# A change to a kernel

A Trainium2 kernel in Tile for eight cores. Each change is traced through the code before it is run; then its result is given, and at the end why.

## The inputs

From the reference program:

~~~python
D_MODEL = 1024
BATCH = 1
SEQ = 1024
DEPTH = 1
DEC_BATCH = 1
DEC_SEQ = 1024
PAST_LEN = 128
HEAD_DIM = 64
A_GROUPS = ((128, 1), (512, 4), (2048, 16))
A_HEADS_PER_GROUP = 4
A_HEADS = A_HEADS_PER_GROUP * len(A_GROUPS)
A_WIDTH = A_HEADS * HEAD_DIM
A_OUT = A_HEADS_PER_GROUP * HEAD_DIM
A_QBLOCK = 64
B_HEADS = 8
B_WIDTH = B_HEADS * HEAD_DIM
GRID_W = 64
NA_ROWS = 8
NA_COLS = 16
NA_QROWS = 8
NA_QCOLS = 16
ROPE_THETA = 500000.0
ROPE_DIMS = HEAD_DIM // 4
D_FF = 4 * D_MODEL
IN_COLS = 3 * A_WIDTH + 3 * B_WIDTH + 2 * D_MODEL
LN_EPS = 1e-5
DEEPNORM_ALPHA = (2.0 * DEPTH) ** 0.25
DEEPNORM_BETA = (8.0 * DEPTH) ** -0.25
NEG_INF = -1e30
kernel_name = "hybrid_dilated_neighbourhood_encoder"
_drawn_inputs = setup_float32
def setup_float32(seed: int = 0) -> dict:
    key = jax.random.key(0)
    ks = jax.random.split(key, 16)
    def nrm(k, shape, scale):
        return jax.random.normal(k, shape, jnp.float32) * scale
    return {
        'x_prompt': nrm(ks[0], (BATCH, SEQ, D_MODEL), 1.0),
        'x_sample': nrm(ks[1], (DEC_BATCH, DEC_SEQ, D_MODEL), 1.0),
        'w_in': nrm(ks[2], (DEPTH, D_MODEL, IN_COLS), D_MODEL ** -0.5),
        'b_gate': nrm(ks[3], (DEPTH, 2, D_MODEL), 0.1),
        'w_branch_a': nrm(ks[4], (DEPTH, A_OUT, D_MODEL), A_OUT ** -0.5),
        'w_branch_b': nrm(ks[5], (DEPTH, B_WIDTH, D_MODEL), B_WIDTH ** -0.5),
        'w_out': nrm(ks[6], (DEPTH, D_MODEL, D_MODEL), DEEPNORM_BETA * D_MODEL ** -0.5),
        'rel_pos_bias': nrm(ks[7], (DEPTH, B_HEADS, 2 * NA_ROWS - 1, 2 * NA_COLS - 1), 0.1),
        'ln1_g': 1.0 + nrm(ks[8], (DEPTH, D_MODEL), 0.02),
        'ln1_b': nrm(ks[9], (DEPTH, D_MODEL), 0.02),
        'w_ff1': nrm(ks[10], (DEPTH, D_MODEL, D_FF), D_MODEL ** -0.5),
        'b_ff1': nrm(ks[11], (DEPTH, D_FF), 0.02),
        'w_ff2': nrm(ks[12], (DEPTH, D_FF, D_MODEL), DEEPNORM_BETA * D_FF ** -0.5),
        'b_ff2': nrm(ks[13], (DEPTH, D_MODEL), 0.02),
        'ln2_g': 1.0 + nrm(ks[14], (DEPTH, D_MODEL), 0.02),
        'ln2_b': nrm(ks[15], (DEPTH, D_MODEL), 0.02),
    }
def setup_float32(seed=0):
    import zlib
    import numpy as np
    out = dict(_drawn_inputs(seed))
    spreads = {}
    factors = {'b_gate': 25.655,
     'rel_pos_bias': 8.0,
     'ln1_g': 7.681,
     'ln1_b': 7.326,
     'b_ff1': 19.572,
     'b_ff2': 120.487,
     'ln2_g': 24.19,
     'ln2_b': 23.892}
    for name, (base, spread) in spreads.items():
        noise = np.random.default_rng([zlib.crc32(name.encode()), seed]).standard_normal(out[name].shape)
        drawn = base * np.exp(spread * noise) if base else spread * noise
        out[name] = jnp.asarray(drawn.astype(out[name].dtype))
    for name, factor in factors.items():
        out[name] = (out[name] * factor).astype(out[name].dtype)
    return out
def setup_inputs():
    return {k: jnp.asarray(v).astype(jnp.bfloat16) for k, v in setup_float32(0).items()}
~~~

## The kernel

This version passes the check below.

~~~python
import numpy as np
import concourse.bass as bass
from concourse import mybir
from concourse.kernels.custom_comms.operand import get_peer_info
from concourse.libnrt import PhysicalAddress, logical_to_physical_core_id
BF = mybir.dt.bfloat16
F32 = mybir.dt.float32
ACT = mybir.ActivationFunctionType
ALU = mybir.AluOpType
NEG = -1e30
ALPHA = 2.0 ** 0.25
EPS = 1e-5
RG = [list(range(8))]
PW = 48
FA = 102
def input_shard_spec():
    return {}
def _np_bf16(a):
    import ml_dtypes
    return np.ascontiguousarray(np.asarray(a, dtype=np.float32).astype(ml_dtypes.bfloat16))
CCOLS = [(0, 23), (8, 31), (24, 31), (40, 24)]
CLO = [8, 0, 0, 0]
def _consts():
    half = 8
    inv = 500000.0 ** (-np.arange(half, dtype=np.float64) / half)
    ang = np.arange(1024, dtype=np.float64)[None, :] * inv[:, None]
    C = np.ones((128, 1024))
    S = np.zeros((128, 1024))
    for b in (0, 64):
        C[b:b + 8] = np.cos(ang)
        C[b + 8:b + 16] = np.cos(ang)
        S[b:b + 8] = -np.sin(ang)
        S[b + 8:b + 16] = np.sin(ang)
    rope = np.concatenate([C, S], 1)
    ident = np.eye(128)
    R = np.zeros((128, 128))
    for b in (0, 64):
        for i in range(8):
            R[b + i + 8, b + i] = 1
            R[b + i, b + i + 8] = 1
    p = np.arange(128)[:, None]
    kk = np.arange(256)[None, :]
    m0 = np.where(np.abs(kk - 64 - p) <= 64, 0, NEG)
    m1a = np.where(np.abs(kk - p) <= 64, 0, NEG)
    m1b = np.where(np.abs(kk - 128 - p) <= 64, 0, NEG)
    k1 = np.arange(128)[None, :]
    m2 = np.where((k1 % 2) == (p % 2), 0, NEG)
    small = np.concatenate([ident, R, m0, m1a, m1b, m2, ident[::-1]], 1)
    mb = []
    for Rr in range(2):
        for Cc in range(4):
            r = 8 * Rr + p // 16
            c = 16 * Cc + p % 16
            c0, n = CCOLS[Cc]
            kr = (4 * Rr + np.arange(12))[None, :, None]
            kc = (c0 + np.arange(n))[None, None, :]
            wr = np.clip(r - 4, 0, 8)[:, :, None]
            wc = np.clip(c - 8, 0, 48)[:, :, None]
            ok = (kr >= wr) & (kr < wr + 8) & (kc >= wc) & (kc < wc + 16)
            mb.append(np.where(ok, 0, NEG).reshape(128, -1))
    maskb = np.concatenate(mb, 1)
    return _np_bf16(rope), _np_bf16(small), _np_bf16(maskb)
def kernel(tc, ins, outs):
    nc = tc.nc
    rope_c, small_c, maskb_c = _consts()
    rope_d = nc.inline_tensor(rope_c, name="rope_c")
    small_d = nc.inline_tensor(small_c, name="small_c")
    maskb_d = nc.inline_tensor(maskb_c, name="maskb_c")
    TB = maskb_c.shape[1]
    pid = nc.partition_id()
    j = pid % 4
    win = ins["w_in"][0].rearrange("(k p) f -> p k f", p=128)
    stgA = nc.dram_tensor("stgA", [1024, FA], F32)
    stgB = nc.dram_tensor("stgB", [1024, 128], BF)
    rbA = nc.dram_tensor("rbA", [8, 128, FA], F32)
    rbB = nc.dram_tensor("rbB", [8, 128, 128], BF)
    vbd = nc.dram_tensor("vbd", [1024, 128], BF)
    rpbd = nc.dram_tensor("rpbd", [2, 24 * PW], BF)
    from contextlib import ExitStack
    es = ExitStack()
    with es:
        P = es.enter_context(tc.tile_pool(name="persist", bufs=1))
        PS = es.enter_context(tc.tile_pool(name="ps", bufs=1, space=bass.MemoryType.PSUM))
        def ps_mm(shape, dt=F32):
            return PS.tile(shape, dt, tag="mm", name="mm", bufs=2)
        def ps_s(shape, dt=F32):
            return PS.tile(shape, dt, tag="s", name="s", bufs=3)
        def ps_t(shape, dt=BF):
            return PS.tile(shape, dt, tag="t", name="t", bufs=2)
        def ps_v(shape, dt=F32):
            return PS.tile(shape, dt, tag="v", name="v", bufs=1)
        small = P.tile([128, 1280], BF, name="small")
        xown = P.tile([128, 2, 1024], BF, name="xown")
        vecs = P.tile([128, 64], F32, name="vecs")
        hb = P.tile([128, 16], F32, name="hb")
        x1T = P.tile([128, 8, 256], BF, name="x1T")
        halfc = P.tile([128, 1], F32, name="halfc")
        ident = small[:, 0:128]
        Rm = small[:, 128:256]
        m0 = small[:, 256:512]
        m1 = [small[:, 512:768], small[:, 768:1024]]
        m2 = small[:, 1024:1152]
        J = small[:, 1152:1280]
        M = es.enter_context(tc.tile_pool(name="mid", bufs=1))
        KB = 1024
        wout = M.tile([128, 8, 1024], BF, name="wout", offset=0)
        mergedT = M.tile([128, 8, 256], BF, name="mergedT", offset=16 * KB)
        wbr = M.tile([128, 6, 1024], BF, name="wbr", offset=20 * KB)
        attnT = M.tile([128, 6, 256], BF, name="attnT", offset=32 * KB)
        sg = M.tile([128, 8, 512], BF, name="sg", offset=35 * KB)
        E = ExitStack()
        EP = E.enter_context(tc.tile_pool(name="early", bufs=1))
        WX = E.enter_context(tc.tile_pool(name="wgx", bufs=1))
        E1 = ExitStack()
        EA = E1.enter_context(tc.tile_pool(name="early1", bufs=1, side="right"))
        xs = WX.tile([128, 8, 1024], BF, name="xs", offset=0)
        xT = EA.tile([128, 8, 1024], BF, name="xT")
        wqkv = EA.tile([128, 8, 960], BF, name="wqkv")
        rope = EA.tile([128, 2048], BF, name="rope")
        maskb = EA.tile([128, TB], BF, name="maskb")
        Eb = EA.tile([128, 2, 16 * PW], BF, name="Eb")
        Er = EA.tile([128, 2, 16 * PW], BF, name="Er")
        rp = EA.tile([2, 24, PW], BF, name="rp")
        vBn = EA.tile([128, 8, 128], BF, name="vBn")
        xoT = EP.tile([128, 8, 256], BF, name="xoT")
        Tb = EP.tile([128, 2, TB], BF, name="Tb")
        vecr = EP.tile([64, 128], BF, name="vecr")
        q01 = EP.tile([128, 1024], BF, name="q01")
        k01 = EP.tile([128, 1024], BF, name="k01")
        q2 = EP.tile([64, 1024], BF, name="q2")
        k2 = EP.tile([64, 1024], BF, name="k2")
        qB = EP.tile([128, 1024], BF, name="qB")
        kB = EP.tile([128, 1024], BF, name="kB")
        vg0 = EP.tile([128, 9, 64], BF, name="vg0")
        vg1 = EP.tile([128, 8, 64], BF, name="vg1")
        vg2 = EP.tile([128, 8, 64], BF, name="vg2")
        vB = EP.tile([128, 16, 128], BF, name="vB")
        oA = [EP.tile([128, 8, 34], F32, name=f"oA{g}") for g in range(3)]
        oB = EP.tile([128, 8, 128], BF, name="oB")
        rA = EP.tile([128, 8, FA], F32, name="rA")
        rB = EP.tile([128, 8, 128], BF, name="rB")
        def et(shape, dt, tag, bufs=2):
            return EP.tile(shape, dt, tag=tag, name=tag, bufs=bufs)
        es.enter_context(tc.manual_schedule(engines={mybir.EngineType.SP, mybir.EngineType.PE}))
        nc.vector.memset(rp[:], 0.0)
        nc.scalar.dma_start(rp[:, 4:19, 8:39], ins["rel_pos_bias"][0, bass.ds(j * 2, 2), :, :])
        nc.scalar.dma_start(rpbd[:, :], rp[:].rearrange("h a b -> h (a b)"))
        for h in range(2):
            src = bass.AP(rpbd, h * 24 * PW, [[PW, 8], [1, 16], [1, 16 * PW]])
            nc.scalar.dma_start(Er[:, h, :], src)
        if True:
            def ldx(t):
                sl = slice(t * 256, (t + 1) * 256)
                nc.sync.dma_start(xs[:, 2 * t:2 * t + 2, :], ins["x_prompt"][0, sl, :].rearrange("(a p) f -> p a f", p=128),
                                  cond=pid < 4)
                nc.gpsimd.dma_start(xs[:, 2 * t:2 * t + 2, :], ins["x_sample"][0, sl, :].rearrange("(a p) f -> p a f", p=128),
                                    cond=pid > 3)
            def ldq(a, off, n, step, w):
                for i in range(n):
                    nc.sync.dma_start(wqkv[:, :, a + i * w:a + (i + 1) * w], win[:, :, bass.ds(j * w + off + i * step, w)])
            nc.sync.dma_start(small[:, 0:256], small_d[:, 0:256])
            nc.sync.dma_start(rope[:], rope_d[:, :])
            ldx(0)
            ldx(1)
            ldq(0, 0, 2, 256, 64)
            ldq(128, 768, 2, 256, 64)
            ldx(2)
            ldx(3)
            ldq(256, 512, 2, 768, 64)
            ldq(640, 1536, 3, 256, 64)
            nc.sync.dma_start(small[:, 256:1280], small_d[:, 256:1280])
            ldq(384, 2304, 2, 512, 128)
            ldq(832, 3328, 1, 512, 128)
            nc.sync.dma_start(xown[:, 0, :], ins["x_prompt"][0, bass.ds(pid * 128, 128), :])
            nc.sync.dma_start(xown[:, 1, :], ins["x_sample"][0, bass.ds(pid * 128, 128), :])
            nc.sync.dma_start(vecr[0:16, :], ins["b_gate"][0].rearrange("g (k p) -> (g k) p", p=128))
            nc.sync.dma_start(vecr[16:24, :], ins["ln1_g"][0].rearrange("(k p) -> k p", p=128))
            nc.sync.dma_start(vecr[24:32, :], ins["ln1_b"][0].rearrange("(k p) -> k p", p=128))
            nc.sync.dma_start(vecr[32:64, :], ins["b_ff1"][0].rearrange("(k p) -> k p", p=128))
            nc.sync.dma_start(maskb[:], maskb_d[:, :])
            wg = [WX.tile([128, 2048], BF, name=f"wg{k}", offset=k * 4 * KB) for k in range(8)]
            for k in range(8):
                nc.sync.dma_start(wg[k][:], win[:, k, 3840:5888])
            nc.sync.dma_start(wbr[:, 0:2, :], ins["w_branch_a"][0].rearrange("(k p) f -> p k f", p=128))
            nc.sync.dma_start(wbr[:, 2:6, :], ins["w_branch_b"][0].rearrange("(k p) f -> p k f", p=128))
            nc.sync.dma_start(wout[:], ins["w_out"][0].rearrange("(k p) f -> p k f", p=128))
        cp = [nc.vector.tensor_copy, nc.scalar.copy]
        def xtr(t):
            pts = [ps_mm([128, 4, 128], BF), ps_t([128, 4, 128], BF)]
            for hh in range(2):
                for k in range(4):
                    kk = 4 * hh + k
                    nc.tensor.transpose(pts[hh][:, k, :], xs[:, t, kk * 128:(kk + 1) * 128], ident)
                cp[hh](xT[:, 4 * hh:4 * hh + 4, t * 128:(t + 1) * 128], pts[hh][:])
        def proj1(a, evac, hf):
            ps = ps_mm([128, 512])
            for k in range(8):
                nc.tensor.matmul(ps[:], wqkv[:, k, a:a + 128], xT[:, k, hf * 512:(hf + 1) * 512],
                                 start=(k == 0), stop=(k == 7))
                if k == 4:
                    flush()
            evac(ps, hf)
        pend = []
        def flush():
            while pend:
                pend.pop(0)[1]()
        def rope_evac(dsts):
            def f(ps, hf):
                sl = slice(hf * 512, (hf + 1) * 512)
                raw = EA.tile([128, 512], BF, tag="raw", name="raw", bufs=2)
                nc.scalar.copy(raw[:], ps[:])
                pend.append([0, lambda: rest(raw, hf, sl)])
            def rest(raw, hf, sl):
                rot = ps_s([128, 512])
                nc.tensor.matmul(rot[:], Rm, raw[:], start=True, stop=True)
                t1 = EA.tile([128, 512], BF, tag="t1", name="t1", bufs=2)
                nc.vector.tensor_mul(t1[:], raw[:], rope[:, hf * 512:(hf + 1) * 512])
                t2 = EA.tile([128, 512], BF, tag="t2", name="t2", bufs=2)
                nc.vector.tensor_mul(t2[:], rot[:], rope[:, 1024 + hf * 512:1024 + (hf + 1) * 512])
                for (p0, n, dst) in dsts:
                    nc.vector.tensor_add(dst[0:n, sl], t1[p0:p0 + n, :], t2[p0:p0 + n, :])
            return f
        def copy_evac(dst, eng):
            def f(ps, hf):
                eng(dst[:, hf * 512:(hf + 1) * 512], ps[:])
            return f
        for hf in range(2):
            for t in range(4 * hf, 4 * hf + 4):
                xtr(t)
                if t == 4:
                    flush()
            proj1(0, rope_evac([(0, 128, q01)]), hf)
            proj1(128, rope_evac([(0, 128, k01)]), hf)
        def vchunk(ps_ap, lhs, a, n):
            for k in range(8):
                nc.tensor.matmul(ps_ap, lhs(k), wqkv[:, k, a:a + n], start=(k == 0), stop=(k == 7))
        psv = ps_mm([128, 8, 64])
        for i in range(1, 8):
            o = 64 + 128 * (i - 1)
            vchunk(psv[:, i, :], lambda k: xT[:, k, o:o + 128], 640, 64)
            if i == 4:
                flush()
        nc.vector.tensor_copy(vg0[:, 1:8, :], psv[:, 1:8, :])
        psv = ps_mm([64, 2, 64])
        for i, o in ((0, 0), (1, 960)):
            vchunk(psv[:, i, :], lambda k: xT[:, k, o:o + 64], 640, 64)
        nc.vector.tensor_copy(vg0[0:64, 0:9:8, :], psv[:])
        def f_v(dst, view, a):
            psv = ps_mm([128, 8, 64])
            for i in range(8):
                for k in range(8):
                    nc.tensor.matmul(psv[:, i, :], view(i, k), wqkv[:, k, a:a + 64], start=(k == 0), stop=(k == 7))
                    if k % 4 == 3:
                        yield 140
            nc.vector.tensor_copy(dst[:], psv[:])
        def f_proj(a, evac):
            for hf in range(2):
                ps = ps_mm([128, 512])
                for k in range(8):
                    nc.tensor.matmul(ps[:], wqkv[:, k, a:a + 128], xT[:, k, hf * 512:(hf + 1) * 512],
                                     start=(k == 0), stop=(k == 7))
                    yield 263
                evac(ps, hf)
        def q_evac(ps, hf):
            for Cc in range(4):
                nc.scalar.copy(qB[:, (hf * 4 + Cc) * 128:(hf * 4 + Cc + 1) * 128].rearrange("p (r c) -> p r c", c=16),
                               ps[:].rearrange("p (r c) -> p r c", c=64)[:, :, 16 * Cc:16 * Cc + 16])
        def f_vB():
            for hf in range(2):
                psv = ps_mm([128, 4, 128])
                for t in range(4):
                    for k in range(8):
                        nc.tensor.matmul(psv[:, t, :], xT[:, k, (hf * 4 + t) * 128:(hf * 4 + t + 1) * 128],
                                         wqkv[:, k, 832:960], start=(k == 0), stop=(k == 7))
                        if k % 4 == 3:
                            yield 280
                nc.vector.tensor_copy(vBn[:, hf * 4:hf * 4 + 4, :], psv[:])
            nc.sync.dma_start(vbd[:, :].rearrange("(t p) f -> p t f", p=128), vBn[:])
            for half in range(4):
                for Cc in range(4):
                    c0, n = CCOLS[Cc]
                    nc.sync.dma_start(vB[0:4 * n, half * 4 + Cc, :],
                                      vbd[:, :].rearrange("(r c) f -> r c f", c=64)[4 * half:4 * half + 4, c0:c0 + n, :])
        offs = {}
        off = 0
        for Rr in range(2):
            for Cc in range(4):
                offs[(Rr, Cc)] = off
                off += 12 * CCOLS[Cc][1]
        def f_bias():
            for h in range(2):
                for q in range(2):
                    ps = ps_mm([128, 8 * PW])
                    nc.tensor.matmul(ps[:], J, Er[:, h, q * 8 * PW:(q + 1) * 8 * PW], start=True, stop=True)
                    nc.scalar.mul(Eb[:, h, q * 8 * PW:(q + 1) * 8 * PW], ps[:], 8.0)
                    yield 200
            for Rr in range(2):
                for Cc in range(4):
                    c0, n = CCOLS[Cc]
                    off = offs[(Rr, Cc)]
                    for h in range(2):
                        ev = Eb[:, h, :].rearrange("p (a b) -> p a b", b=PW)
                        ev = ev[:, 4 - 4 * Rr:16 - 4 * Rr, CLO[Cc]:CLO[Cc] + n]
                        nc.gpsimd.tensor_add(Tb[:, h, off:off + 12 * n].rearrange("p (a b) -> p a b", b=n), ev,
                                             maskb[:, off:off + 12 * n].rearrange("p (a b) -> p a b", b=n))
        def f_xo():
            pvv = ps_t([128, 64], BF)
            nc.tensor.transpose(pvv[:], vecr[:], ident[0:64, 0:64])
            nc.vector.tensor_copy(vecs[:], pvv[:])
            nc.vector.tensor_scalar(hb[:], vecs[:, 0:16], 0.5, None, ALU.mult)
            for s in range(2):
                pt = ps_mm([128, 8, 128], BF)
                for k in range(8):
                    nc.tensor.transpose(pt[:, k, :], xown[:, s, k * 128:(k + 1) * 128], ident)
                    if k % 4 == 3:
                        yield 280
                nc.vector.tensor_copy(xoT[:, :, s * 128:(s + 1) * 128], pt[:])
        def f_gates():
            for f in range(8):
                ps = ps_mm([128, 512])
                th = et([128, 512], BF, "thm", 2)
                for g in range(2):
                    for k in range(8):
                        nc.tensor.matmul(ps[:, g * 256:(g + 1) * 256], wg[k][:, g * 1024 + f * 128:g * 1024 + (f + 1) * 128],
                                         xoT[:, k, :], start=(k == 0), stop=(k == 7))
                        if k % 2 == 1:
                            yield 270
                for g in range(2):
                    nc.scalar.activation(th[:, g * 256:(g + 1) * 256], ps[:, g * 256:(g + 1) * 256], ACT.Tanh,
                                         bias=hb[:, g * 8 + f:g * 8 + f + 1], scale=0.5)
                nc.vector.tensor_scalar(sg[:, f, :], th[:], 0.5, 0.5, ALU.mult, ALU.add)
        fillers = [
            ("vg1", f_v(vg1, lambda i, k: xT[:, k, :].rearrange("p (s r) -> p r s", r=4)[:, i // 2, 128 * (i % 2):128 * (i % 2) + 128], 704)),
            ("qk2", f_proj(256, rope_evac([(0, 64, q2), (64, 64, k2)]))),
            ("vB", f_vB()),
            ("vg2", f_v(vg2, lambda i, k: xT[:, k, :].rearrange("p (m r) -> p r m", r=8)[:, i, :], 768)),
            ("bias", f_bias()),
            ("qB", f_proj(384, q_evac)),
            ("kB", f_proj(512, copy_evac(kB, nc.scalar.copy))),
            ("xo", f_xo()),
            ("gates", f_gates()),
        ]
        done = set()
        credit = [0.0]
        def step():
            name, gen = fillers[0]
            try:
                c = next(gen)
                for p in pend:
                    p[0] += 1
                while pend and pend[0][0] > 3:
                    pend.pop(0)[1]()
                return c
            except StopIteration:
                done.add(name)
                fillers.pop(0)
                return 0
        def fill(ns):
            credit[0] += ns
            while fillers and credit[0] > 0:
                credit[0] -= step()
        def require(*names):
            while not all(n in done for n in names):
                step()
            if names:
                flush()
        def block(q, k, mask, nk, chunks, fin, den, alt=False):
            c = {}
            def s1():
                ps = ps_s([128, nk])
                nc.tensor.matmul(ps[:], q(), k(), start=True, stop=True)
                st = ps
                negm = et([128, 1], F32, "negm", 4)[:, 0:1] if den is None else den[0]
                nc.vector.tensor_tensor_reduce(out=st[:, 0:nk], in0=ps[:], in1=mask, scale=-0.125, scalar=3e38,
                                               op0=ALU.add, op1=ALU.min, accum_out=negm)
                pb = et([128, 384], BF, "pb", 3)
                d = et([128, 1], F32, "den", 4)[:, 0:1] if den is None else den[1]
                nc.scalar.activation(pb[:, 0:nk], st[:, 0:nk], ACT.Exp, scale=-1.0, bias=negm, accum_out=d)
                c["pb"], c["d"] = pb, d
            def s2():
                pb = c["pb"]
                pt = ps_t([128, 3, 128], BF)
                ptb = et([128, 3, 128], BF, "ptb", 3)
                cpy = nc.scalar.copy if alt else nc.vector.tensor_copy
                o = 0
                for ci, (n, v) in enumerate(chunks):
                    nc.tensor.transpose(pt[0:n, ci, :], pb[:, o:o + n], ident)
                    o += n
                if all(ch[0] == chunks[0][0] for ch in chunks):
                    n = chunks[0][0]
                    cpy(ptb[0:n, 0:len(chunks), :], pt[0:n, 0:len(chunks), :])
                else:
                    for ci, (n, v) in enumerate(chunks):
                        cpy(ptb[0:n, ci, :], pt[0:n, ci, :])
                c["ptb"] = ptb
            def s3():
                pv = ps_v([128, 64])
                for ci, (n, v) in enumerate(chunks):
                    nc.tensor.matmul(pv[:], c["ptb"][0:n, ci, :], v, start=(ci == 0), stop=(ci == len(chunks) - 1))
                fin(pv, c["d"])
            return s1, s2, s3
        def finA(g, i):
            def f(pv, d):
                nc.scalar.copy(oA[g][:, i, 0:32].bitcast(BF), pv[:])
                if i == 7:
                    if g == 0:
                        nc.gpsimd.dma_start(stAv[0].rearrange("(b p) f -> p b f", p=128), oA[0][:])
                    elif g == 1:
                        for h in range(2):
                            nc.gpsimd.dma_start(stAv[1][512 * h:512 * h + 512, :].rearrange("(p r) f -> p r f", r=4),
                                                oA[1][:].rearrange("p (r h) f -> p h r f", h=2)[:, h])
                    else:
                        nc.gpsimd.dma_start(stAv[2].rearrange("(p i) f -> p i f", i=8), oA[2][:])
                        exchange_A()
            return f
        def exchange_A():
            with tc.collective(replica_groups=RG, shared_outs=[rbA[:, :, :]], sems=1) as cc:
                (recv,) = cc.sems
                inc = cc.remote_dma_broadcast_einops(rbA[:, :, :].rearrange("a b c -> (a b c)"),
                                                     stgA[:, :].rearrange("a b -> (a b)"),
                                                     remote_sem=recv, rearrange="R (S c) -> S (R c)")
                cc.wait_inc(recv, inc, acquire=[rbA[:, :, :]])
            nc.gpsimd.dma_start(rA[:], rbA[:, :, :].rearrange("r p f -> p r f"))
        def stA(g, i):
            return (oA[g][:, i, 32:33], oA[g][:, i, 33:34])
        def finB(i, h):
            def f(pv, d):
                rc = et([128, 1], F32, "rc", 4)
                nc.vector.reciprocal(rc[:], d)
                nc.vector.tensor_scalar(oB[:, i, 64 * h:64 * h + 64], pv[:], rc[:, 0:1], None, ALU.mult)
                if h == 1:
                    Rr, Cc = i // 4, i % 4
                    dst = stgB[:, :].rearrange("(r c) f -> r c f", c=64)[8 * Rr:8 * Rr + 8, 16 * Cc:16 * Cc + 16, :]
                    nc.sync.dma_start(dst, oB[:, i, :])
            return f
        stAv = [stgA[:, g * 34:(g + 1) * 34] for g in range(3)]
        q1v = q01[64:128, :].rearrange("p (s r) -> p r s", r=4)
        k1v = k01[64:128, :].rearrange("p (s r) -> p r s", r=4)
        q2v = q2[:].rearrange("p (m r) -> p r m", r=8)
        k2v = k2[:].rearrange("p (m r) -> p r m", r=8)
        qBv = qB[:].rearrange("p (b q) -> p b q", q=128)
        kBv = kB[:].rearrange("p (r c) -> p r c", c=64)
        jobs = []
        for i in range(8):
            lo, hi = max(0, 128 * i - 64), min(1024, 128 * i + 192)
            ch = [(64 if c in (0, 8) else 128, vg0[0:64 if c in (0, 8) else 128, c, :]) for c in (i, i + 1)]
            mo = lo - (128 * i - 64)
            jobs.append(((), block(lambda i=i: q01[0:64, 128 * i:128 * i + 128], lambda lo=lo, hi=hi: k01[0:64, lo:hi],
                                   m0[:, mo:mo + hi - lo], hi - lo, ch, finA(0, i), stA(0, i)), 930))
        for i in range(8):
            r, h = i // 2, i % 2
            jobs.append((("vg1",), block(lambda r=r, h=h: q1v[:, r, 128 * h:128 * h + 128], lambda r=r: k1v[:, r, :], m1[h], 256,
                                         [(128, vg1[:, 2 * r, :]), (128, vg1[:, 2 * r + 1, :])], finA(1, i), stA(1, i)), 930))
        for i in range(8):
            jobs.append((("vg2", "qk2"), block(lambda i=i: q2v[:, i, :], lambda i=i: k2v[:, i, :], m2, 128,
                                               [(128, vg2[:, i, :])], finA(2, i), stA(2, i)), 930))
        for Rr in range(2):
            for Cc in range(4):
                c0, n = CCOLS[Cc]
                i = Rr * 4 + Cc
                for h in range(2):
                    o = offs[(Rr, Cc)]
                    ch = [(4 * n, vB[0:4 * n, (Rr + a) * 4 + Cc, 64 * h:64 * h + 64]) for a in range(3)]
                    jobs.append((("vB", "qB", "kB", "bias", "xo"),
                                 block(lambda h=h, i=i: qBv[64 * h:64 * h + 64, i, :],
                                       lambda h=h, Rr=Rr, c0=c0, n=n: kBv[64 * h:64 * h + 64, 4 * Rr:4 * Rr + 12, c0:c0 + n],
                                       Tb[:, h, o:o + 12 * n], 12 * n, ch, finB(i, h), None, alt=(h == 1)), 430))
        e1_open = True
        N = len(jobs)
        for i in range(N + 3):
            w = jobs[min(i, N - 1)][2]
            if i < N:
                require(*jobs[i][0])
                if i >= 24 and e1_open:
                    e1_open = False
                    E1.close()
                    F1C = ExitStack()
                    F1 = F1C.enter_context(tc.tile_pool(name="ff1", bufs=1, side="right", reuse_waits="tile"))
                    wff1 = [F1.tile([128, 4096], BF, name=f"wff1_{k}") for k in range(8)]
                    for k in range(4):
                        nc.sync.dma_start(wff1[k][:], ins["w_ff1"][0, k * 128:(k + 1) * 128, :])
                jobs[i][1][0]()
            fill(w / 2)
            if 0 <= i - 2 < N:
                jobs[i - 2][1][1]()
            fill(w / 2)
            if 0 <= i - 3 < N:
                jobs[i - 3][1][2]()
        with tc.collective(replica_groups=RG, shared_outs=[rbB[:, :, :]], sems=1) as cc:
            (recv,) = cc.sems
            inc = cc.remote_dma_broadcast_einops(rbB[:, :, :].rearrange("a b c -> (a b c)"),
                                                 stgB[:, :].rearrange("a b -> (a b)"),
                                                 remote_sem=recv, rearrange="R (S c) -> S (R c)")
            cc.wait_inc(recv, inc, acquire=[rbB[:, :, :]])
        nc.sync.dma_start(rB[:], rbB[:, :, :].rearrange("r p f -> p r f"))
        for k in range(4, 8):
            nc.sync.dma_start(wff1[k][:], ins["w_ff1"][0, k * 128:(k + 1) * 128, :])
        require("gates")
        st = rA[:].bitcast(BF).rearrange("p r (g f) -> p r g f", f=68)
        stf = rA[:].rearrange("p r (g f) -> p r g f", f=34)
        cf = EP.tile([128, 8, 3], F32, name="cf")
        mm_ = EP.tile([128, 8], F32, name="mmx")
        nc.vector.tensor_copy(cf[:], stf[:, :, :, 32])
        nc.vector.tensor_reduce(mm_[:], cf[:], mybir.AxisListType.X, ALU.min)
        nc.vector.tensor_sub(cf[:], mm_[:].unsqueeze(2).to_broadcast([128, 8, 3]), cf[:])
        nc.scalar.activation(cf[:], cf[:], ACT.Exp)
        dn = EP.tile([128, 8, 3], F32, name="dn")
        nc.vector.tensor_mul(dn[:], cf[:], stf[:, :, :, 33])
        ds_ = EP.tile([128, 8], F32, name="ds_")
        nc.vector.tensor_reduce(ds_[:], dn[:], mybir.AxisListType.X, ALU.add)
        nc.vector.reciprocal(ds_[:], ds_[:])
        nc.vector.tensor_mul(cf[:], cf[:], ds_[:].unsqueeze(2).to_broadcast([128, 8, 3]))
        tg = [EP.tile([128, 8, 64], BF, name=f"tg{g}") for g in range(3)]
        for g in range(3):
            nc.vector.tensor_mul(tg[g][:], st[:, :, g, 0:64], cf[:, :, g].unsqueeze(2).to_broadcast([128, 8, 64]))
        nc.vector.tensor_add(tg[0][:], tg[0][:], tg[1][:])
        nc.vector.tensor_add(tg[0][:], tg[0][:], tg[2][:])
        for s in range(2):
            pt = ps_t([128, 2, 128], BF)
            for k in range(2):
                nc.tensor.transpose(pt[:, k, :], tg[0][:, 4 * s + 2 * k:4 * s + 2 * k + 2, :].rearrange("p a b -> p (a b)"), ident)
            nc.vector.tensor_copy(attnT[:, 0:2, s * 128:(s + 1) * 128], pt[:])
        for s in range(2):
            pt = ps_t([128, 4, 128], BF)
            for k in range(4):
                nc.tensor.transpose(pt[:, k, :], rB[:, 4 * s + k, :], ident)
            nc.vector.tensor_copy(attnT[:, 2:6, s * 128:(s + 1) * 128], pt[:])
        def branch(s, f):
            ps = (ps_mm if f % 2 else ps_s)([128, 256])
            fs = slice(f * 128, (f + 1) * 128)
            ts = slice(s * 128, (s + 1) * 128)
            for k in range(2):
                nc.tensor.matmul(ps[:, 0:128], wbr[:, k, fs], attnT[:, k, ts], start=(k == 0), stop=(k == 1))
            for k in range(2, 6):
                nc.tensor.matmul(ps[:, 128:256], wbr[:, k, fs], attnT[:, k, ts], start=(k == 2), stop=(k == 5))
            tm = P.tile([128, 256], BF, tag="tmb", name="tmb", bufs=2)
            nc.vector.tensor_mul(tm[:].rearrange("p (g t) -> p g t", g=2), ps[:].rearrange("p (g t) -> p g t", g=2),
                                 sg[:, f, :].rearrange("p (g s t) -> p s g t", g=2, s=2)[:, s])
            nc.vector.tensor_add(mergedT[:, f, ts], tm[:, 0:128], tm[:, 128:256])
        for f in range(8):
            branch(0, f)
        for f in range(4):
            branch(1, f)
        E.close()
        L = es.enter_context(tc.tile_pool(name="late", bufs=1, reuse_waits="tile"))
        wff2 = [L.tile([128, 4, 1024], BF, name=f"wff2_{k}") for k in range(8)]
        gb = L.tile([128, 5, 1024], BF, name="gb")
        z = [L.tile([128, 1024], F32, name=f"z{s}") for s in range(2)]
        xh = [L.tile([128, 1024], BF, name=f"xh{s}") for s in range(2)]
        def lt(shape, dt, tag, bufs=2):
            return L.tile(shape, dt, tag=tag, name=tag, bufs=bufs)
        for q in range(8):
            nc.sync.dma_start(wff2[q][:], ins["w_ff2"][0, q * 512:(q + 1) * 512, :].rearrange("(k p) f -> p k f", p=128))
        for i, nm in enumerate(["ln1_g", "ln1_b", "b_ff2", "ln2_g", "ln2_b"]):
            nc.sync.dma_start(gb[:, i, :], ins[nm][0:1, :].to_broadcast([128, 1024]))
        nc.gpsimd.memset(halfc[:], -0.5)
        nc.vector.scalar_tensor_tensor(gb[:, 1, :], gb[:, 1, :], ALPHA, gb[:, 2, :], ALU.mult, ALU.add)
        def ln_stats(zt):
            stt = lt([128, 2, 6], F32, "stt")
            for h in range(2):
                nc.vector.bn_stats(stt[:, h, :], zt[:, h * 512:(h + 1) * 512])
            mv = lt([128, 2], F32, "mv")
            nc.vector.bn_aggr(mv[:], stt[:].rearrange("p a b -> p (a b)"))
            rs = lt([128, 1], F32, "rs")
            nc.vector.tensor_scalar(rs[:], mv[:, 1:2], EPS, None, ALU.add)
            nc.gpsimd.tensor_tensor(rs[:], rs[:], halfc[:], ALU.pow)
            return mv, rs
        def wo(s):
            for h in range(2):
                ps = ps_mm([128, 512])
                hs = slice(h * 512, (h + 1) * 512)
                for k in range(8):
                    nc.tensor.matmul(ps[:], mergedT[:, k, s * 128:(s + 1) * 128], wout[:, k, hs], start=(k == 0), stop=(k == 7))
                nc.vector.scalar_tensor_tensor(z[s][:, hs], xown[:, s, hs], ALPHA, ps[:], ALU.mult, ALU.add)
            mv, rs = ln_stats(z[s])
            nc.vector.tensor_scalar(xh[s][:], z[s][:], mv[:, 0:1], rs[:, 0:1], ALU.subtract, ALU.mult)
        def x1t(s):
            pts = [ps_t([128, 4, 128], BF) for _ in range(2)]
            for k in range(8):
                nc.tensor.transpose(pts[k % 2][:, k // 2, :], xh[s][:, k * 128:(k + 1) * 128], ident)
            for k in range(8):
                pk = pts[k % 2][:, k // 2, :]
                if k % 2:
                    nc.scalar.activation(x1T[:, k, s * 128:(s + 1) * 128], pk, ACT.Identity, bias=vecs[:, 24 + k:25 + k], scale=vecs[:, 16 + k:17 + k])
                else:
                    nc.vector.tensor_scalar(x1T[:, k, s * 128:(s + 1) * 128], pk, vecs[:, 16 + k:17 + k], vecs[:, 24 + k:25 + k], ALU.mult, ALU.add)
        def ff1(f, t0, n):
            ps = ps_mm([128, 256]) if n == 256 else ps_s([128, 128])
            for k in range(8):
                nc.tensor.matmul(ps[:], wff1[k][:, f * 128:(f + 1) * 128], x1T[:, k, t0:t0 + n], start=(k == 0), stop=(k == 7))
            rl = lt([128, 256], BF, "rl", 3)
            nc.scalar.activation(rl[:, 0:n], ps[:], ACT.Relu, bias=vecs[:, 32 + f:33 + f])
            nc.vector.tensor_mul(hidT[:, f, t0:t0 + n], rl[:, 0:n], rl[:, 0:n])
        wo(0)
        for f in range(4, 8):
            branch(1, f)
        wo(1)
        hidT = M.tile([128, 32, 256], BF, name="hidT", offset=20 * KB)
        xr = [M.tile([128, 1024], F32, name=f"xr{s}", offset=(36 + 4 * s) * KB) for s in range(2)]
        NF = 9
        x1t(0)
        for f in range(NF):
            ff1(f, 0, 128)
        x1t(1)
        for f in range(NF):
            ff1(f, 128, 128)
        for f in range(NF, 32):
            ff1(f, 0, 256)
        for s in range(2):
            nc.gpsimd.tensor_mul(xr[s][:], xh[s][:], gb[:, 0, :])
            nc.vector.scalar_tensor_tensor(xr[s][:], xr[s][:], ALPHA, gb[:, 1, :], ALU.mult, ALU.add)
        F1C.close()
        GP = es.enter_context(tc.tile_pool(name="gat", bufs=1, side="right", reuse_waits="tile"))
        gat = [GP.tile([128, 8, 1024], BF, name=f"gat{s}") for s in range(2)]
        with tc.collective(replica_groups=RG, shared_outs=[gat[0][:], gat[1][:]], sems=2) as cc:
            for s in range(2):
                for h in range(2):
                    ps = ps_mm([128, 512])
                    hs = slice(h * 512, (h + 1) * 512)
                    for f in range(32):
                        nc.tensor.matmul(ps[:], hidT[:, f, s * 128:(s + 1) * 128], wff2[f // 4][:, f % 4, hs], start=(f == 0), stop=(f == 31))
                    nc.vector.tensor_add(z[s][:, hs], ps[:], xr[s][:, hs])
                mv, rs = ln_stats(z[s])
                nc.vector.tensor_scalar(xh[s][:], z[s][:], mv[:, 0:1], rs[:, 0:1], ALU.subtract, ALU.mult)
                nc.vector.tensor_mul(xh[s][:], xh[s][:], gb[:, 3, :])
                nc.vector.tensor_add(xh[s][:], xh[s][:], gb[:, 4, :])
                recv = cc.sems[s]
                for arm in tc.SwitchCoreId([mybir.EngineType.Pool], n=128):
                    rank = arm.logical % 8
                    base = arm.logical - rank
                    phys = [PhysicalAddress.from_phys(logical_to_physical_core_id(base + r, 0)) for r in range(8)]
                    peer = [get_peer_info(phys[r], phys[0]) for r in range(8)]
                    if rank == 0:
                        if s == 0:
                            cc.wait_entry_barrier(synchronizes=[])
                        cc.wait_inc(recv, sum(bin(peer[r].peer_dma_mask).count("1") for r in range(1, 8)), acquire=[gat[s][:]])
                    else:
                        cc.remote_dma(gat[s][:, rank, :], xh[s][:], remote_sem=recv, pid=peer[rank].peer_pid,
                                      routing_id=peer[rank].peer_routing_id, dma_engine_mask=peer[rank].peer_dma_mask)
                nc.sync.dma_start(outs[s][0, 0:128, :], xh[s][:], cond=pid < 1)
                nc.sync.dma_start(outs[s][0, 128:1024, :].rearrange("(r p) f -> p r f", p=128), gat[s][:, 1:8, :], cond=pid < 1)
~~~

## The check

Each version is built for the chip and then run in the instruction-level simulator with its race detector on. The run must end, and the outputs must be finite and agree with the reference within bounds. A version can fail by a data race, a semaphore race, a deadlock, NaN or inf, wrong values, a read of memory that it has not written, or a refusal by the build. The simulator fills memory that was never written with NaN and refuses most reads of bytes that still belong to an earlier tile. Tile gives a tile its slot at its first write; tiles of one tag take their slots in the order in which the code first writes them, while other ready work may be reordered; a deadlock over slots is found when the kernel is built. The race detector takes semaphore waits and drains, with what follows from them, as order. Queue order serves between TensorE's matmuls and transposes, except in the row-tile case below; on another engine it does not order a compute instruction's write after an earlier compute instruction's read, whatever the distance. It also counts as data races, when nothing orders them, two engines on one PSUM bank and 32-partition quadrant, reads included; two matmuls from different row tiles of one tiling mode into one bank and quadrant; and two Pool instructions in which different Q7 cores both read or both write the same 16 partitions, the cores being counted from each operand's start partition. A wait on an engine's compute instruction covers its earlier compute instructions. Most reads of SBUF or PSUM bytes last written under another tensor's name are refused, padding included.

## Change 1, to the kernel above

~~~diff
--- before.py
+++ after.py
@@ -143,18 +143,21 @@
             return EP.tile(shape, dt, tag=tag, name=tag, bufs=bufs)
         es.enter_context(tc.manual_schedule(engines={mybir.EngineType.SP, mybir.EngineType.PE}))
         nc.vector.memset(rp[:], 0.0)
-        nc.scalar.dma_start(rp[:, 4:19, 8:39], ins["rel_pos_bias"][0, bass.ds(j * 2, 2), :, :])
-        nc.scalar.dma_start(rpbd[:, :], rp[:].rearrange("h a b -> h (a b)"))
+        nc.gpsimd.dma_start(rp[:, 4:19, 8:39], ins["rel_pos_bias"][0, bass.ds(j * 2, 2), :, :])
+        nc.gpsimd.dma_start(rpbd[:, :], rp[:].rearrange("h a b -> h (a b)"))
         for h in range(2):
             src = bass.AP(rpbd, h * 24 * PW, [[PW, 8], [1, 16], [1, 16 * PW]])
-            nc.scalar.dma_start(Er[:, h, :], src)
+            nc.gpsimd.dma_start(Er[:, h, :], src)
         if True:
+            dps = []
             def ldx(t):
                 sl = slice(t * 256, (t + 1) * 256)
-                nc.sync.dma_start(xs[:, 2 * t:2 * t + 2, :], ins["x_prompt"][0, sl, :].rearrange("(a p) f -> p a f", p=128),
+                dp = nc.sync.dma_start(xs[:, 2 * t:2 * t + 2, :], ins["x_prompt"][0, sl, :].rearrange("(a p) f -> p a f", p=128),
                                   cond=pid < 4)
-                nc.gpsimd.dma_start(xs[:, 2 * t:2 * t + 2, :], ins["x_sample"][0, sl, :].rearrange("(a p) f -> p a f", p=128),
+                ds = nc.scalar.dma_start(xs[:, 2 * t:2 * t + 2, :], ins["x_sample"][0, sl, :].rearrange("(a p) f -> p a f", p=128),
                                     cond=pid > 3)
+                dps.append(dp.ins.name)
+                tc.declare_no_dep(ds.ins, dp.ins, reason="each core runs one of the two loads")
             def ldq(a, off, n, step, w):
                 for i in range(n):
                     nc.sync.dma_start(wqkv[:, :, a + i * w:a + (i + 1) * w], win[:, :, bass.ds(j * w + off + i * step, w)])
@@ -190,7 +193,10 @@
             for hh in range(2):
                 for k in range(4):
                     kk = 4 * hh + k
-                    nc.tensor.transpose(pts[hh][:, k, :], xs[:, t, kk * 128:(kk + 1) * 128], ident)
+                    tr = nc.tensor.transpose(pts[hh][:, k, :], xs[:, t, kk * 128:(kk + 1) * 128], ident)
+                    tc.add_manual_dep(tr.ins, dps[t // 2],
+                                      mybir.DependencyInfo(mybir.DependencyClass.Sync, mybir.DependencyReason.DATA),
+                                      reason="the other of the two loads")
                 cp[hh](xT[:, 4 * hh:4 * hh + 4, t * 128:(t + 1) * 128], pts[hh][:])
         def proj1(a, evac, hf):
             ps = ps_mm([128, 512])
~~~

### Trace

1. The hunks in order.
 - Hunk 1a moves four loads and stores (`rp`, `rpbd`, two `Er`) from `nc.scalar` to `nc.gpsimd`. Shapes and indices stay the same.
 - Hunk 1b keeps the `x_prompt` load on `nc.sync` and moves the `x_sample` load from `nc.gpsimd` to `nc.scalar`. The name of each prompt load goes into `dps`. `tc.declare_no_dep(ds.ins, dp.ins, ...)` removes the edge between the pair. The bytes are `xs[:, 2t:2t+2, :]`.
 - Hunk 2 adds to each transpose in `xtr` a Sync edge on `dps[t // 2]`. It touches no PSUM tag and no shape.

2. The bias chain, hunk 1a. `nc.vector.memset(rp[:], 0.0)` writes [2, 24, 48]. The first load writes `rp[:, 4:19, 8:39]`, that is 2 x 15 runs of 31 bf16, or 62 bytes each. The store sends 2 rows of 24*48 = 1152 elements to `rpbd`. The two loads read `rpbd` and fill `Er[:, h, :]`, 128 partitions of 768 elements.
 Is anything left unordered by the new queue? The memset-to-load, load-to-store and store-to-load orders are dependencies on `rp` and `rpbd`, which Tile derives from accesses and turns into semaphore waits. They do not come from sharing a queue. The Trainium skill's DMA page says that a queue would not give such an order anyway, so the scalar version already needed the same waits. Each pair is a traced access on a named tensor, so the order follows the data to the new engine.

3. Are the operands legal for a Pool-issued DMA? None of the four transposes. All are bf16 to bf16, so no cast arises. The source index `bass.ds(j * 2, 2)` needs the core number on Pool, and Pool already evaluated `cond=pid > 3` for the old load. The source pattern for `Er` is [[48, 8], [1, 16], [1, 768]] at h*1152. Its last element for h = 1 is 1152 + 336 + 15 + 767 = 2270, and `rpbd` has 2304 elements. It overlaps only on the source side, where repetition is harmless. Descriptor counts are about 30, 2, 128 and 128, far less than the old `x_sample` loads and the later exchange need to justify concern.

4. Do other Pool instructions meet these DMAs badly? The Pool compute that follows is `nc.gpsimd.tensor_add(Tb..., ev, maskb...)`. It reads `Eb`, written by `nc.scalar.mul` from a matmul with `Er`. The path Er -> matmul -> Eb -> Pool runs forward only, so Pool waits on nothing that it would itself have to issue later.

5. The loads into `xs`, hunk 1b. For t = 0 both loads name `xs[:, 0:2, :]`; for t = 3, `xs[:, 6:8, :]`. The conditions are `pid < 4` and `pid > 3`. For pid 0 to 3 only the prompt load moves data; for pid 4 to 7 only the sample load. Could two writes meet on one core? pid = 3 gives true and false, pid = 4 gives false and true; no integer satisfies both. With the edge dropped there is still a single writer of these bytes on each core.

6. Does a reader still wait for the load that ran? Before the change, the sample load waited on the prompt load as a write after a write, so a transpose waiting on the sample load alone covered both. With that edge gone, the last writer on record is `ds`, and a wait on `ds` would say nothing about `dp` on cores 0 to 3. That would be a race on four cores if nothing replaced it.
 Hunk 2 supplies the replacement: `tc.add_manual_dep(tr.ins, dps[t // 2], ... DependencyClass.Sync ...)`. The argument order is dependent instruction first, then the name of the one depended on; the wording for `issue_after`, an edge to `ins` from each traced instruction, agrees with this. Sync, unlike NoSync, asks for a semaphore wait.

7. Indices for hunk 2. `ldx` is called as 0, 1, 2, 3, so `dps` holds the loads in that order before `xtr` is called at all. `xtr(0)` and `xtr(1)` take `dps[0]`, rows 0 to 255; `xtr(4)` takes `dps[2]`, blocks 4 and 5; `xtr(7)` takes `dps[3]`. Block t lies in load t // 2 each time. All eight transposes of a block get the edge, since the call stands inside the loop over k. `xs` has no other reader: `xT` is read afterwards.

8. Later users of the same bytes. `xs` is 8*1024*2 = 16 KiB at offset 0, and `wg[0]` to `wg[3]` sit at 0, 4, 8 and 12 KiB. Their loads on `nc.sync` may write only once `xs` is released, and the release depends on all accessors: four prompt loads, four sample loads and 64 transposes. Every transpose now waits on both of its loads, so the wait on PE covers the writes too. Does the manual order of SP make a cycle? The `wg` loads wait for transposes 0 to 7, which need `small`, `ldx(0)` to `ldx(3)` and `xT`; all of those DMAs are issued earlier on SP. Copies to `xT` run on DVE and ACT with nothing from `wg`.

9. The ACT queue. The sample loads come first in program order there, ahead of the `cp[1]` copies, and depend on nothing written later. `xs` is the first tile at its offset in `WX`, so its first write, whichever of the pair it is, waits for no earlier tile. The condition's core number is available on ACT, which evaluated `j * 2` before. SP and ACT loads are both hardware-generated and spread over the same 16 engines; the Trainium skill's DMA page warns that two in-flight transfers on one semaphore can satisfy a wait early. Semaphore assignment is Tile's, and the passing kernel already issued from both queues. No hand-written wait is added.

10. Does a skipped load still release its waiter? Each transpose waits on one load that is skipped on its core. In the passing kernel, cores 4 to 7 already waited through a skipped `dp`, and cores 0 to 3 through a skipped `ds` before the first transpose. The printed lines do not show the mechanism on ACT, but SP and Pool show that a skipped conditional load completes its count.

11. Weighing. The riskiest new access is the transposes' read of `xs` on cores 0 to 3, whose order after the prompt load no longer comes by way of the sample load. The Sync edge on `dps[t // 2]` closes it with the right index for every block. The unordered write pair is closed by the disjoint conditions, and the bias chain keeps its data edges. What remains is the builder's treatment of the two dependency calls. The forecast is that the version passes.

Verdict before the run: it passes the check (chance of passing: 88 in 100).

### Result

The version passed the check.

## Why change 1 passed

A near version failed with a data race:

~~~text
concourse.bass_interp.WorkerRaceCondition: Worker process crashed during simulation: 1 (exit code 1), 2 (exit code 1), 4 (exit code 1)
Worker 1 raised bass_rust.RaceCondition: Single-core race (core 0)
WRITE(xs_130) without proper synchronization with prior op READ(xs_130) which is PE instruction #1, but this WRITE is only synchronized with PE instructions through #0. The current op is SDMA packets on HWDGE queue of SP (qSPDynamicHW) engines 0,1,2,3,4,5,6,7,8,9,10,11,12,13,14,15 (#2 on engine 0).
Prior Instruction I-3489 :  PE Ldweights wait:S[DMAHW0_88]>=16 in=[dt.bfloat16@xs_130_set:[[8192, 128], [1, 128]]] is_transpose=True tile_size=(128, 128) tile_position=(0, 0)  layer=timed_kernel
[cut]
~~~

From that version to this one:

~~~diff
--- before.py
+++ after.py
@@ -150,4 +150,5 @@
             nc.gpsimd.dma_start(Er[:, h, :], src)
         if True:
+            dps = []
             def ldx(t):
                 sl = slice(t * 256, (t + 1) * 256)
@@ -156,4 +157,5 @@
                 ds = nc.scalar.dma_start(xs[:, 2 * t:2 * t + 2, :], ins["x_sample"][0, sl, :].rearrange("(a p) f -> p a f", p=128),
                                     cond=pid > 3)
+                dps.append(dp.ins.name)
                 tc.declare_no_dep(ds.ins, dp.ins, reason="each core runs one of the two loads")
             def ldq(a, off, n, step, w):
@@ -192,5 +194,8 @@
                 for k in range(4):
                     kk = 4 * hh + k
-                    nc.tensor.transpose(pts[hh][:, k, :], xs[:, t, kk * 128:(kk + 1) * 128], ident)
+                    tr = nc.tensor.transpose(pts[hh][:, k, :], xs[:, t, kk * 128:(kk + 1) * 128], ident)
+                    tc.add_manual_dep(tr.ins, dps[t // 2],
+                                      mybir.DependencyInfo(mybir.DependencyClass.Sync, mybir.DependencyReason.DATA),
+                                      reason="the other of the two loads")
                 cp[hh](xT[:, 4 * hh:4 * hh + 4, t * 128:(t + 1) * 128], pts[hh][:])
         def proj1(a, evac, hf):
~~~

The place most likely to break is the read of `xs` on the cores that run the prompt load. `tc.declare_no_dep(ds.ins, dp.ins, ...)` removes the write-after-write edge, so the sample load, the last recorded writer, no longer waits for `dp`. A transpose that waits only on `ds` then knows nothing of `dp`.

The near version has the same `declare_no_dep` but lacks `dps` and the manual edge. Its message reports core 0, where `pid < 4` holds: a WRITE of `xs_130` by a DMA on `qSPDynamicHW` collides with a READ by "PE instruction #1", an `Ldweights` that waits on a single semaphore, `S[DMAHW0_88]>=16`. On SP's queue only the prompt loads write `xs`, and the first of them follows the loads of `small` and `rope`, so it is #2 counted from 0. The semaphore is likely that of the ACT sample load, skipped on core 0.

The added `tc.add_manual_dep(tr.ins, dps[t // 2], ... DependencyClass.Sync ...)` gives each transpose a wait on the prompt load of its own block: `dps[0]` for t = 0 and 1, up to `dps[3]` for 6 and 7. The rule comes from the message: the write and the read must be synchronized, directly or through another wait. In the kernel before the change, the retained edge from sample load to prompt load made the single wait cover both. The two writes themselves need no order, because `pid < 4` and `pid > 3` exclude each other.

The trace in hindsight. The forecast was right, and by the real cause. Step 6 decided it: it named the lost cover on cores 0 to 3 and the Sync edge that replaces it; the near version's race on core 0 confirms that danger. Step 7's indices recount correctly.

Step 8 is false where it says that "all of those DMAs are issued earlier on SP": the sample loads of `ldx(0)` to `ldx(3)` are issued on ACT. Its list of needs is also short. The transposes read only `xs` and `ident`, which lies in `small`; they need `xT` through the order of PE, where blocks 4 to 7 follow the first `proj1` calls, and those read `wqkv` as well. The `wqkv` loads for these calls stand ahead of the `wg` loads on SP, so its conclusion of no cycle stands.

Steps 6 and 10 rested on the builder's unprinted handling: argument order of `add_manual_dep`, and a skipped load completing its count. The pass settles both for the simulator; no chip run is shown.

To carry over. When a dependency between two conditional loads of one buffer is declared away, check that every reader waits on both loads, since a wait on the last recorded writer no longer covers the other one.
